# A change to a kernel

A Trainium2 kernel in Tile. Each change is traced through the code before it is run; then its result is given, and at the end why.

## The inputs

From the reference program:

~~~python
D_MODEL = 1024
BATCH = 1
SEQ = 512
DEPTH = 2
DEC_BATCH = 8
DEC_SEQ = 4
PAST_LEN = 256
PAGE_SIZE = 128
MIX = D_MODEL
MIX_A = MIX // 2
H_A = 4
DA = MIX_A // (2 * H_A)
DV_A = 2 * DA
MIX_B = MIX - MIX_A
H_B = 4
DB = MIX_B // H_B
HI = 8
DI = 64
TOPK_MAX = 256
QBLOCK = 128
MIX_C = MIX // 2
MIX_D = MIX - MIX_C
POOL_WINDOWS = (2, 4, 8, 16)
N_POOL_GROUPS = len(POOL_WINDOWS)
C_GROUP = MIX_C // N_POOL_GROUPS
POOL_BUF = max(POOL_WINDOWS) - 1
CHUNK = 128
D_GROUPS = 4
D_GROUP_W = MIX_D // D_GROUPS
D_FF = 4 * D_MODEL
N_EVEN = (DEPTH + 1) // 2
N_ODD = DEPTH // 2
ALPHA = (2 * DEPTH) ** 0.25
BETA = (8 * DEPTH) ** -0.25
EPS = 1e-5
E_SIZES = (2 * H_A * DA, 2 * H_A * DA, H_A * DV_A, H_B * DB, DB, DB, HI * DI, DI, HI)
E_COLS = sum(E_SIZES)
O_COLS = MIX_C + 2 * MIX_D
kernel_name = 'hybrid_diffattn_dsa_pool_sgu_step'
~~~

The reference program's inputs, by name, type and shape:

~~~text
x_prompt: float32 [1, 512, 1024]
x_sample: float32 [8, 4, 1024]
cache_a: float32 [1, 20, 128, 4, 256]
cache_b: float32 [1, 20, 128, 320]
state_pool: float32 [1, 8, 15, 512]
page_table: int32 [8, 2]
w_in_e: float32 [1, 1024, 2888]
lam_e: float32 [1, 4, 64]
subln_g: float32 [1, 128]
w_out_e: float32 [1, 1024, 1024]
w_in_o: float32 [1, 1024, 1536]
w_pool: float32 [1, 4, 128, 128]
pool_scale: float32 [1, 512]
sgu_g: float32 [1, 512]
sgu_b: float32 [1, 512]
w_s: float32 [1, 4, 128, 128]
b_s: float32 [1, 4, 128]
w_out_o: float32 [1, 1024, 1024]
w_mlp1: float32 [2, 1024, 4096]
w_mlp2: float32 [2, 4096, 1024]
ln_g: float32 [2, 2, 1024]
ln_b: float32 [2, 2, 1024]
~~~

## The kernel

This version passes the check below. Parts that the changes do not touch are left out, as marked.

~~~python
import math
from contextlib import ExitStack
import numpy as np
import concourse.bass as bass
import concourse.tile as tile
from concourse import mybir
from concourse._compat import with_exitstack
F32 = mybir.dt.float32
F32R = mybir.dt.float32r
I32 = mybir.dt.int32
AF = mybir.ActivationFunctionType
OP = mybir.AluOpType
AX = mybir.AxisListType
PSUM = bass.MemoryType.PSUM
NEG = -1.0e30
SENT = -3.0e38
BIG = 3.0e38
ALPHA = 4.0 ** 0.25
EPS = 1e-5
LAM_INIT = 0.8 - 0.6 * math.exp(0.0)
TH = (256, 288)
WIN = (2, 4, 8, 16)
SK, SV, SKB, SVB, SKI, SQ, SQB, SQI = 0, 4, 8, 9, 10, 11, 15, 19
WIDE = (1, 2, 4, 5, 6)
# ... lines 25 to 27 left out
def bcast_rows(ap, n):
    return bass.AP(tensor=ap.tensor, offset=ap.offset, ap=[[0, 128], [1, n]])
@with_exitstack
def step(ctx: ExitStack, tc, I, O):
    nc = tc.nc
    V, A, G, PE, SP = nc.vector, nc.scalar, nc.gpsimd, nc.tensor, nc.sync
    consts = ctx.enter_context(tc.tile_pool(name="consts", bufs=1))
    acts = ctx.enter_context(tc.tile_pool(name="acts", bufs=2))
    wp = ctx.enter_context(tc.tile_pool(name="wp", bufs=1))
    psum = ctx.enter_context(tc.tile_pool(name="psum", bufs=1, space=PSUM))
    def pmm():
        p = psum.tile([128, 512], F32, name="mm", bufs=3)
        return p
    def ps_s():
        p = psum.tile([128, 512], F32, name="s", bufs=2)
        return p
    def ps_t():
        p = psum.tile([128, 512], F32, name="t", bufs=2)
        return p
    def ps_o():
        p = psum.tile([128, 512], F32, name="o", bufs=1)
        return p
    NW = 3
    state = {"n": 0, "wide": None, "lo": "G"}
    later = []
    def flush():
        while later:
            later.pop(0)()
    def piece(src, cols=128, parts=1, dma=None):
        raw = wp.tile([128, 8, 128], F32, name="wraw", bufs=2)
# ... lines 58 to 66 left out
        hi = pool.tile([128, 8, 128], F32R, name="whi", bufs=nb)
        lo = pool.tile([128, 8, 128], F32R, name="wlo", bufs=nb)
        e = {"G": G, "V": V}[state["lo"][n % len(state["lo"])]]
        for i in range(parts):
            k = slice(8 // parts * i, 8 // parts * (i + 1))
            (dma or SP).dma_start(raw[:, k, :cols], src[:, k])
            A.activation(hi[:, k], raw[:, k], AF.Copy)
            e.tensor_sub(lo[:, k], raw[:, k], hi[:, k].bitcast(F32))
# ... lines 75 to 78 left out
    def proj(w, x, nk=8, w0=0, x0=0, pivot=None):
        wh, wl = w
        xh, xl = x
        p = pmm()
        o = p[:, :xh.shape[2]]
        for k in range(nk):
            PE.matmul(o, wh[:, w0 + k], xh[:, x0 + k], start=k == 0, stop=False)
            PE.matmul(o, wh[:, w0 + k], xl[:, x0 + k], start=False, stop=False)
            PE.matmul(o, wl[:, w0 + k], xh[:, x0 + k], start=False, stop=k == nk - 1 and pivot is None)
        if pivot is not None:
            PE.matmul(o, pivw, pivot, start=False, stop=True)
        return o
    def act_pair(name, hf):
        h = acts.tile([128, 8, TH[hf]], F32R, name=f"{name}h{hf}", bufs=1)
        l = acts.tile([128, 8, TH[hf]], F32R, name=f"{name}l{hf}", bufs=1)
        return h, l
    jp = consts.tile([128, 128], I32)
    G.iota(jp, pattern=[[1, 128]], base=0, channel_multiplier=-1)
    ident = consts.tile([128, 128], F32)
    V.tensor_scalar(ident, jp, 0.0, None, op0=OP.is_equal)
    ones = consts.tile([128, 128], F32)
    V.memset(ones, 1.0 / 1024.0)
    ones1 = consts.tile([128, 128], F32)
    V.memset(ones1, 1.0)
    pivw = consts.tile([128, 128], F32R)
    A.activation(pivw, ones1, AF.Copy, scale=-1.0 / 128.0)
    epsc = consts.tile([128, 1], F32)
    V.memset(epsc, EPS)
    mhalf = consts.tile([128, 4], F32)
    V.memset(mhalf, -0.5)
    lng = consts.tile([128, 2, 2, 8], F32)
    lnb = consts.tile([128, 2, 2, 8], F32)
    lnba = consts.tile([128, 2, 2, 8], F32)
    def ln_consts():
        SP.dma_start(lng, I["ln_g"])
        SP.dma_start(lnb, I["ln_b"])
        G.tensor_scalar(lnba, lnb, ALPHA, None, op0=OP.mult)
    X = [None, None]
    OA = [None, None]
    p1 = None
    Z = []
    def lnt(name, hf, bufs=1):
        t = (p1 if name != "rl" else state["wide"][0]).tile([128, TH[hf]], F32, name=f"{name}{hf}", bufs=bufs)
        return t
    class Norm:
        def __init__(self, hf, l, i, ps=None):
            self.hf, self.l, self.i = hf, l, i
            self.ps = ps
            self.zh = self.acc = self.q = None
            self.n = 0
        def add(self, m, w, x, **part):
# ... lines 130 to 133 left out
            if self.zh is None:
                self.zh = p1.tile([128, n], F32R, name=f"zh{hf}")
                A.activation(self.zh, z, AF.Copy)
                pv = (self.ps or ps_o)()[:, :n]
                PE.matmul(pv, pivw, self.zh, start=True, stop=True)
                V.tensor_add(z, z, pv)
            self.n += 1
            if self.n == 1:
# ... lines 142 to 144 left out
                return
            e = G if self.i == 0 and self.n < 7 else V
            last = self.acc
            if self.n == 2:
# ... lines 149 to 153 left out
            if self.n == 5:
                A.activation(p1.tile([128, 1], F32, name="warm"), sq[:, 0:1], AF.Sqrt)
        def finish(self, out=None, between=()):
# ... lines 157 to 162 left out
            if 4 * l + 2 * i + hf in WIDE:
                ms, qs = ((self.ps or p)()[:, :n] for p in (ps_t, ps_s))
                PE.matmul(ms, ones, self.acc, start=True, stop=True)
                PE.matmul(qs, ones, self.q, start=True, stop=True)
                mb, t, rb = lnt("mu", hf), lnt("q", hf), lnt("acc", hf)
                A.activation(t, ms, AF.Square)
# ... lines 169 to 176 left out
            else:
                blocks = [0, 128] + [160] * hf
                nb = len(blocks)
                st = (self.ps or ps_s)()
                for b, t0 in enumerate(blocks):
                    PE.matmul(st[:, b:b + 1], self.acc[:, t0:t0 + 128], ones[:, 0:1], start=True, stop=True)
                    PE.matmul(st[:, 3 + b:4 + b], self.q[:, t0:t0 + 128], ones[:, 0:1], start=True, stop=True)
                sb = p1.tile([128, 4, 3], F32, name=f"st{hf}")
                mu, q, r, t = (sb[:, j, :nb] for j in range(4))
# ... lines 186 to 194 left out
                def spread(v, ps, e):
                    o = ps()[:, :n]
                    for b, t0 in enumerate(blocks):
                        d = p1.tile([128, 128], F32, name="dg", bufs=3)
                        if e is A:
                            A.activation(d, ident, AF.Copy, scale=v[:, b:b + 1])
                        else:
                            e.tensor_scalar(d, ident, v[:, b:b + 1], None, op0=OP.mult)
                        if b < 2:
                            PE.matmul(o[:, t0:t0 + 128], ones1, d, start=True, stop=True)
                        else:
                            PE.matmul(o[:, 256:], ones1, d[:, 96:], start=True, stop=True)
                    return o
                mb = lnt("mu", hf)
                A.activation(mb, spread(mu, self.ps or ps_t, A), AF.Copy)
                rb = spread(r, self.ps or ps_s, V)
            if out is None:
                X[hf] = act_pair("xa", hf)
                xh, xl = X[hf]
            for m in range(8):
                g, b = lng[:, l, i, m:m + 1], lnb[:, l, i, m:m + 1]
                zm = z[:, m]
                (G if m % 2 else V).tensor_sub(zm, zm, mb)
                V.scalar_tensor_tensor(zm, zm, g, rb, op0=OP.mult, op1=OP.mult)
                if out is None:
                    A.activation(xh[:, m], zm, AF.Identity, bias=b)
                    V.scalar_tensor_tensor(xl[:, m], zm, b, xh[:, m].bitcast(F32), op0=OP.add, op1=OP.subtract)
                    A.activation(zm, zm, AF.Identity, bias=lnba[:, l, i, m:m + 1], scale=ALPHA)
                else:
                    A.activation(zm, zm, AF.Identity, bias=b)
                    if m % 2 or m == 6:
                        a = m - (m < 6)
                        SP.dma_start(out[:, a:m + 1], z[:, a:m + 1])
# ... lines 228 to 232 left out
    pk = ck.enter_context(tc.tile_pool(name="pk", bufs=1))
    with ExitStack() as c0:
        ce = c0.enter_context(ExitStack())
        pe = ce.enter_context(tc.tile_pool(name="pe", bufs=1, side="right"))
        p0 = c0.enter_context(tc.tile_pool(name="p0", bufs=1))
        NE = 9
        NS = 3
        def etile():
            e = p0.tile([128, 512], F32, name="e", bufs=NE)
            return e
        state["lo"] = "V"
        W0 = piece(I["w_kiw"], 72, dma=A)
        for hf in range(2):
            X[hf] = act_pair("xa", hf)
            n = 1 if hf else 2
            for k in range(0, 8, n):
                raw = etile()[:, :n * TH[hf]].rearrange("p (a b) -> p a b", a=n)
                (A if hf else SP).dma_start(raw, I[f"x{hf}"][:, k:k + n])
                A.activation(X[hf][0][:, k:k + n], raw, AF.Copy)
                V.tensor_sub(X[hf][1][:, k:k + n], raw, X[hf][0][:, k:k + n].bitcast(F32))
        later.append(ln_consts)
        tri = p0.tile([128, 512], F32)
        V.memset(tri[:, :384], 0.0)
        V.tensor_scalar(tri[:, 384:], jp, 0.0, NEG, op0=OP.is_gt, op1=OP.mult)
        pt_i = pe.tile([128, 16], I32)
        SP.dma_start(pt_i, bcast_rows(I["page_table"], 16))
        pt_f = pe.tile([128, 16], F32)
        V.tensor_copy(pt_f, pt_i)
        prow = pe.tile([128, 1], F32)
        G.iota(prow, pattern=[[0, 1]], base=0, channel_multiplier=1, allow_small_or_imprecise_dtypes=True)
        rows = pk.tile([128, 16], I32)
        V.tensor_scalar(rows, pt_f, 128.0, prow, op0=OP.mult, op1=OP.add)
        rows64 = pe.tile([128, 8], I32)
        for g in range(2):
            r_ = slice(64 * g, 64 * g + 64)
            V.tensor_scalar(rows64[r_], pt_f[r_, g::2], 64.0, prow[0:64], op0=OP.mult, op1=OP.add)
        def gather(out, src, i, r=rows):
            G.indirect_dma_start(out=out, out_offset=None, in_=src,
                                 in_offset=bass.IndirectOffsetOnAxis(ap=r[:, i:i + 1], axis=0))
        kx = pe.tile([128, 8, 128], F32)
        def g_kx(s):
            later.append(lambda: gather(kx[:, s], I["cache_i"], s, rows64))
        for s in range(8):
            g_kx(s)
        kvb = pe.tile([128, 8, 2, 256], F32)
        def g_kvb(i):
            later.append(lambda: gather(kvb[:, i // 2, i % 2], I["cache_b"], i))
        for i in range(16):
            g_kvb(i)
        lamr = pe.tile([128, 4, 64], F32)
        SP.dma_start(lamr.rearrange("p a b -> p (a b)"), bcast_rows(I["lam"], 256))
        lscr = pe.tile([128, 64], F32)
        ldot = pe.tile([128, 2], F32)
# ... lines 286 to 289 left out
        nlam = pk.tile([128, 1], F32)
        V.tensor_sub(nlam, ldot[:, 1:2], ldot[:, 0:1])
        V.tensor_scalar(nlam, nlam, -LAM_INIT, None, op0=OP.add)
        g08 = pk.tile([128, 1], F32)
        SP.dma_start(g08, I["subln_g"])
        V.tensor_scalar(g08, g08, 1.0 - LAM_INIT, None, op0=OP.mult)
        S = pk.tile([128, 23, 32], F32)
        wsrc = I["w_in_e"]
        cnt = {"w": 0, "ev": 0}
        def copy_out(out, in_):
            cnt["ev"] += 1
            if cnt["ev"] % 2:
                A.activation(out, in_, AF.Copy)
            else:
                V.tensor_copy(out, in_)
        def eproj(slot, name="e", bufs=NE):
            w = piece(wsrc[cnt["w"]])
            cnt["w"] += 1
            e = p0.tile([128, 512], F32, name=name, bufs=bufs)
            for hf in range(2):
                p = proj(w, X[hf])
                A.activation(e[:, 256 * hf:256 * hf + 256], p[:, :256], AF.Copy)
                if hf:
                    V.tensor_copy(S[:, slot], p[:, 256:])
            return e
        def vproj(slot):
            return eproj(slot, "v", 2)
        def stack_tile():
            t = p0.tile([128, 2, 512], F32R, name="st", bufs=NS)
            return t
        LOW, HIGH = slice(0, 64), slice(64, 128)
        KI = etile()
        KK = pe.tile([128, 2, 512], F32R)
        for hf in range(2):
            p = proj(W0, X[hf])
            c = slice(256 * hf, 256 * hf + 256)
            A.activation(KK[LOW, 0, c], p[LOW, :256], AF.Copy)
            A.activation(KK[HIGH, 0, c], p[LOW, :256], AF.Copy)
# ... lines 328 to 333 left out
        wn = pe.tile([128, 4, 8], F32)
        work = {}
        for qi in (3, 2, 1):
            pt = ps_t()
            PE.transpose(pt[:, :128], KI[:, 128 * qi:128 * qi + 128], ident)
            V.tensor_scalar(wn[:, qi], pt[:, 64:72], float(np.float32(8 ** -0.5)) * 0.125, None, op0=OP.mult)
            work[qi] = pe.tile([128, 128 * (qi + 1)], F32, name=f"wk{qi}")
        def index_scores(qi, c, U):
            L = 128 * (qi + 1)
            wk = work[qi]
            for par in range(2):
                h = 2 * c + par
                s = ps_s()
                for i in range(2):
                    PE.matmul(s[:, :L], U[:, par, 128 * qi:128 * qi + 128], KK[:, i, :L], start=i == 0, stop=i == 1)
                r = p0.tile([128, 512], F32, name="relu", bufs=2)
                A.activation(r[:, :L], s[:, :L], AF.Relu)
                V.scalar_tensor_tensor(wk, r[:, :L], wn[:, qi, h:h + 1], tri[:, 512 - L:] if h == 0 else wk,
                                       op0=OP.mult, op1=OP.add)
        def stacked(U, p, c):
            for par, (own_, other) in enumerate(((LOW, HIGH), (HIGH, LOW))):
                A.activation(U[own_, par, c], p[own_, :256], AF.Copy)
                V.tensor_sub(U[other, par, c], p[own_, :256], U[own_, par, c].bitcast(F32))
        def topk(wk, rounds):
            n = wk.shape[0]
            for _ in range(rounds):
                m8 = pe.tile([128, 8], F32, name="m8", bufs=4)
                V.max(m8[:n], wk)
                V.match_replace(wk, m8[:n], wk, SENT)
            V.tensor_scalar(wk, wk, SENT, NEG, op0=OP.not_equal, op1=OP.mult)
        for c in range(4):
            w = piece(wsrc[cnt["w"]])
            cnt["w"] += 1
            U = stack_tile()
            for hf in range(2):
                p = proj(w, X[hf])
                stacked(U, p, slice(256 * hf, 256 * hf + 256))
                if hf:
                    V.tensor_copy(S[:, SQI + c], p[:, 256:])
            for qi in (3, 2, 1):
                index_scores(qi, c, U)
        state["lo"] = "G"
        m32 = pe.tile([32, 8, 4], F32)
# ... lines 377 to 381 left out
        erep = pe.tile([32, 4, 32], F32)
        V.tensor_copy(erep, ident[:32, None, :32].to_broadcast([32, 4, 32]))
        erepb = pe.tile([32, 8, 4, 4], F32)
# ... lines 385 to 388 left out
        smask = pk.tile([128, 288], F32)
        V.memset(smask[:, :256], 0.0)
        pt = ps_t()
        PE.matmul(pt[:, :32], erepf, m32f, start=True, stop=True)
        V.tensor_copy(smask[:, 256:], pt[:, :32])
        selmb = pe.tile([128, 288], F32)
        def sample_index():
            qis = pe.tile([128, 8, 8, 4], F32)
# ... lines 397 to 401 left out
            pt = ps_t()
            PE.transpose(pt[:32, :128], S[:, SKI], ident)
            wns = pe.tile([32, 8], F32)
            V.tensor_scalar(wns, pt[:32, 64:72], float(np.float32(8 ** -0.5)) * 0.125, None, op0=OP.mult)
            selt = pe.tile([32, 8, 8, 4], F32)
            V.tensor_copy(selt, ident[:32, :32].rearrange("p (s t) -> p s t", t=4)[:, :, None, :]
                          .to_broadcast([32, 8, 8, 4]))
            V.tensor_mul(selt, selt, wns[:, None, :, None].to_broadcast([32, 8, 8, 4]))
            sel = pe.tile([128, 2, 32], F32)
            for st in range(2):
                pt = ps_t()
                PE.transpose(pt[:, :32], selt[:, 4 * st:4 * st + 4].rearrange("p s h t -> p (s h t)"),
                             ident[:32, :32])
                V.tensor_copy(sel[:, st], pt[:, :32])
            rs = []
            for st in range(2):
                d = [ps_s(), ps_s()]
                for s4 in range(4):
                    s = 4 * st + s4
                    for g in range(2):
                        PE.matmul(d[g][32 * s4:32 * s4 + 32, :128],
                                  qis[64 * g:64 * g + 64, s].rearrange("p h t -> p (h t)"),
                                  kx[64 * g:64 * g + 64, s], start=True, stop=True)
                PE.matmul(d[0][:, 128:160], qis[0:64, 4 * st:4 * st + 4].rearrange("p s h t -> p (s h t)"),
                          S[0:64, SKI], start=True, stop=True)
                r = p0.tile([128, 512], F32, name="relu", bufs=2)
                A.activation(r[:, 0:128], d[0][:, :128], AF.Relu)
                A.activation(r[:, 256:288], d[0][:, 128:160], AF.Relu)
                A.activation(r[:, 128:256], d[1][:, :128], AF.Relu)
                rs.append(r)
            sc = ps_t()
            for st in range(2):
                PE.matmul(sc[:32, :288], sel[:, st], rs[st][:, :288], start=st == 0, stop=st == 1)
            wks = pe.tile([32, 296], F32)
            V.memset(wks[:, 288:], SENT)
            V.memset(wks[:, 288:295], BIG)
            V.tensor_copy(wks[:, :256], sc[:32, :256])
            V.tensor_add(wks[:, 256:288], sc[:32, 256:288], m32f)
            return wks
        def sample_select(wks):
            topk(wks[:, :295], 9)
            pt = ps_t()
            PE.matmul(pt[:, :288], erepb.rearrange("p a b c -> p (a b c)"), wks[:, :288], start=True, stop=True)
            A.activation(selmb, pt[:, :288], AF.Copy)
        def soft(s, L, mask, scale, name, sums, pool=p0):
            sm = pool.tile([128, 512 if pool is p0 else 288], F32, name=name, bufs=2 if pool is p0 else 1)
            nb = pool.tile([128, 1], F32, name="nb", bufs=4)
            V.tensor_tensor_reduce(out=sm[:, :L], in0=s, in1=mask, scale=-scale, scalar=BIG,
                                   op0=OP.add, op1=OP.min, accum_out=nb)
            A.activation(sm[:, :L], sm[:, :L], AF.Exp, bias=nb, scale=-1.0, accum_out=sums)
            return sm
        def rms_rows(o, r1, n, w, pool=p0):
            on = pool.tile([128, n, 128], F32, name="on" + w, bufs=1)
            V.tensor_mul(on, o, r1[:, :, None].to_broadcast([128, n, 128]))
            sq = pool.tile([128, n, 128], F32, name="relu", bufs=2)
            A.activation(sq, on, AF.Square)
            ss = pool.tile([128, n], F32, name="ss" + w)
            V.tensor_reduce(ss, sq, axis=AX.X, op=OP.add)
            V.tensor_scalar(ss, ss, 1.0 / 128.0, EPS, op0=OP.mult, op1=OP.add)
            G.tensor_tensor(ss, ss, mhalf[:, :n], op=OP.pow)
            V.tensor_mul(on, on, ss[:, :, None].to_broadcast([128, n, 128]))
            return on
        for hf in range(2):
            OA[hf] = act_pair("ha", hf)
        def split_to(hf, ktile, cols, src, scale=None):
            oh, ol = OA[hf]
            c0_, c1_ = cols
            hi, lo = oh[:, ktile, c0_:c1_], ol[:, ktile, c0_:c1_]
            if scale is not None:
                A.activation(hi, src, AF.Copy, scale=scale)
                V.scalar_tensor_tensor(lo, src, scale, hi.bitcast(F32), op0=OP.mult, op1=OP.subtract)
            else:
                A.activation(hi, src, AF.Copy)
                V.tensor_sub(lo, src, hi.bitcast(F32))
        def diff_head(h):
            q = eproj(SQ + h)
            k = eproj(SK + h)
            v = vproj(SV + h)
            SP.dma_start(O["a_p"][h, 0], k)
            SP.dma_start(O["a_p"][h, 1], v)
            return q, k, v
        VN = {}
        def diff_values(h):
            pt = ps_t()
            for j in range(4):
                PE.transpose(pt[:, 128 * j:128 * j + 128], QKV[h][2][:, 128 * j:128 * j + 128], ident)
            VN[h] = p0.tile([128, 4, 128], F32, name="vn", bufs=2)
            A.activation(VN[h].rearrange("p a b -> p (a b)"), pt, AF.Copy)
        def diff_attn(h, qis):
            q, k, _ = QKV[h]
            n = len(qis)
            sums = p0.tile([128, 2, 4], F32, name="sums", bufs=2)
            o = ps_o()
            for i, qi in enumerate(qis):
                L = 128 * (qi + 1)
                e = []
                s2 = None
                for m in range(2):
                    if L > 256 or m == 0:
                        s2 = ps_s()
                    s = s2[:, 256:] if L <= 256 and m else s2
                    PE.matmul(s[:, :L], q[64 * m:64 * m + 64, 128 * qi:128 * qi + 128], k[64 * m:64 * m + 64, :L],
                              start=True, stop=True)
                    e.append(soft(s[:, :L], L, tri[:, 512 - L:], 0.125, f"sm{m}", sums[:, m, i:i + 1]))
                c = p0.tile([128, 1], F32, name="c", bufs=2)
                V.reciprocal(c, sums[:, 1, i:i + 1])
                V.scalar_tensor_tensor(c, c, nlam, sums[:, 0, i:i + 1], op0=OP.mult, op1=OP.mult)
                V.scalar_tensor_tensor(e[0][:, :L], e[1][:, :L], c, e[0][:, :L], op0=OP.mult, op1=OP.add)
                pt = ps_t()
                for j in range(qi + 1):
                    PE.transpose(pt[:, 128 * j:128 * j + 128], e[0][:, 128 * j:128 * j + 128], ident)
                at = p0.tile([128, 512], F32, name="at", bufs=2)
                copy_out(at[:, :L], pt[:, :L])
                for j in range(qi + 1):
                    PE.matmul(o[:, 128 * i:128 * i + 128], at[:, 128 * j:128 * j + 128], VN[h][:, j],
                              start=j == 0, stop=j == qi)
            r1 = p0.tile([128, 4], F32, name="r1", bufs=2)
            V.reciprocal(r1[:, :n], sums[:, 0, :n])
            on = rms_rows(o[:, :128 * n].rearrange("p (a b) -> p a b", a=n), r1[:, :n], n, "")
            pt = ps_t()
            for i in range(n):
                PE.transpose(pt[:, 128 * i:128 * i + 128], on[:, i], ident)
            for i in range(0, n, 2):
                split_to(qis[i] // 2, h, (0, 256), pt[:, 128 * i:128 * i + 256], g08)
        def sparse_block(qi, QB, KB, vbn):
            L = 128 * (qi + 1)
            mask = tri[:, 384:] if qi == 0 else work[qi]
            o = ps_o()
            for h in range(4):
                s = ps_s()
                PE.matmul(s[:, :L], QB[h][:, 128 * qi:128 * qi + 128], KB[:, :L], start=True, stop=True)
                su = p0.tile([128, 1], F32, name="su", bufs=2)
                e = soft(s[:, :L], L, mask, float(np.float32(128 ** -0.5)), f"sm{h % 2}", su)
                V.reciprocal(su, su)
                V.tensor_scalar(e[:, :L], e[:, :L], su, None, op0=OP.mult)
                pt = ps_t()
                for j in range(qi + 1):
                    PE.transpose(pt[:, 128 * j:128 * j + 128], e[:, 128 * j:128 * j + 128], ident)
                at = p0.tile([128, 512], F32, name="at", bufs=2)
                copy_out(at[:, :L], pt[:, :L])
                for j in range(qi + 1):
                    PE.matmul(o[:, 128 * h:128 * h + 128], vbn[:, j], at[:, 128 * j:128 * j + 128],
                              start=j == 0, stop=j == qi)
            oh, ol = OA[qi // 2]
            c0_ = 128 * (qi % 2)
            ov = o.rearrange("p (a b) -> p a b", a=4)
            hi, lo = oh[:, 4:8, c0_:c0_ + 128], ol[:, 4:8, c0_:c0_ + 128]
            A.activation(hi, ov, AF.Copy)
            V.tensor_sub(lo, ov, hi.bitcast(F32))
        QKV = {}
        B = {}
        def sparse_proj():
            B["K"] = eproj(SKB)
            v = vproj(SVB)
            SP.dma_start(O["b_p"][0], B["K"])
            SP.dma_start(O["b_p"][1], v)
            B["Q"] = [eproj(SQB + h) for h in range(4)]
            pt = ps_t()
            for j in range(4):
                PE.transpose(pt[:, 128 * j:128 * j + 128], v[:, 128 * j:128 * j + 128], ident)
            B["V"] = p0.tile([128, 4, 128], F32, name="vbn")
            A.activation(B["V"].rearrange("p a b -> p (a b)"), pt, AF.Copy)
        vsn = pk.tile([32, 5, 128], F32)
        def new_values(a, n):
            pt = ps_t()
            for i in range(n):
                j = a + i
                PE.transpose(pt[:32, 128 * i:128 * i + 128], S[:, SV + j if j < 4 else SVB], ident)
            V.tensor_copy(vsn[:, a:a + n].rearrange("p a b -> p (a b)"), pt[:32, :128 * n])
        def to_oa(ktile, n, src, scale):
            oh, ol = OA[1]
            hi, lo = oh[:, ktile:ktile + n, 256:], ol[:, ktile:ktile + n, 256:]
            i = src.rearrange("p (a b) -> p a b", a=n)
            if scale is not None:
                A.activation(hi, i, AF.Copy, scale=scale)
                V.scalar_tensor_tensor(lo, i, scale, hi.bitcast(F32), op0=OP.mult, op1=OP.subtract)
            else:
                A.activation(hi, i, AF.Copy)
                V.tensor_sub(lo, i, hi.bitcast(F32))
        def sample_sparse():
            z = stack_tile().bitcast(F32).rearrange("p a (b c d) -> p (a b) c d", b=2, c=2)
            G.memset(z, 0.0)
            def own(i):
                t = z[:, i]
                return bass.AP(tensor=t.tensor, offset=t.offset, ap=[list(t.ap[0]), [144, 2], [32, 4], [4, 4], [1, 4]])
            qz, attz = z[:, 2], (z[:, 0], z[:, 1])
            for q in range(2):
                V.tensor_copy(own(2)[:, q], S[:, SQB:SQB + 4, :].rearrange("p h (a q t) -> p q a h t", q=2, t=4)[:, q])
            sc = ps_s()
            strips = [slice(32 * a, 32 * a + 32) for a in range(4)]
            for q in range(2):
                for r_ in strips:
                    PE.matmul(sc[r_, 256:288], qz[:, q, r_], S[:, SKB], start=q == 0, stop=q == 1)
            for q in range(2):
                for a, r_ in enumerate(strips):
                    PE.matmul(sc[r_, :256], qz[:, q, r_], kvb[:, 2 * a + q, :, :128], start=q == 0, stop=q == 1)
            su = p0.tile([128, 1], F32, name="su", bufs=2)
            e = soft(sc[:, :288], 288, selmb, float(np.float32(128 ** -0.5)), "sm0", su)
            V.reciprocal(su, su)
            V.tensor_scalar(e[:, :288], e[:, :288], su, None, op0=OP.mult)
            pt = ps_t()
            for g in range(2):
                PE.transpose(pt[:, 128 * g:128 * g + 128], e[:, 128 * g:128 * g + 128], ident)
            PE.transpose(pt[:32, 256:384], e[:, 256:288], ident)
            atn = p0.tile([32, 128], F32, name="atn")
            V.tensor_copy(atn, pt[:32, 256:384])
            for g in range(2):
                for q in range(2):
                    copy_out(own(g)[:, q], pt[:, 128 * g:128 * g + 128].rearrange("p (a q h t) -> p q a h t", q=2, h=4,
                                                                                  t=4)[:, q])
            o = ps_o()
            for i in range(4):
                q, g = i // 2, i % 2
                for a, r_ in enumerate(strips):
                    PE.matmul(o[r_, :128], attz[g][:, q, r_], kvb[:, 2 * a + q, g, 128:], start=i == 0, stop=False)
            for r_ in strips:
                PE.matmul(o[r_, :128], atn[:, r_], vsn[:, 4], start=False, stop=True)
            ot = p0.tile([128, 128], F32, name="ot")
            A.activation(ot, o[:, :128], AF.Copy)
            pt = ps_t()
            PE.transpose(pt[:, :128], ot, ident)
            oh, ol = OA[1]
            v = pt[:, :128].rearrange("p (s h t) -> p h s t", h=4, t=4)
            hi, lo = (x[:, 4:8, 256:].rearrange("p h (s t) -> p h s t", t=4) for x in (oh, ol))
            A.activation(hi, v, AF.Copy)
            V.tensor_sub(lo, v, hi.bitcast(F32))
        def run(tok):
            k, x = tok[0], tok[1:]
            if k == "T":
                topk(work[int(x)], 16)
            elif tok == "PS":
                sparse_proj()
            elif k == "P":
                QKV[int(x)] = diff_head(int(x))
            elif k == "V":
                diff_values(int(x))
            elif k == "A":
                diff_attn(int(x[0]), {"": range(4), "a": (0, 1), "b": (2, 3)}[x[1:]])
            elif tok == "SI":
                B["w"] = sample_index()
            elif tok == "SS":
                sample_select(B["w"])
            elif tok == "SX":
                flush()
                new_values(4, 1)
                sample_sparse()
            elif k == "S":
                sparse_block(int(x), B["Q"], B["K"], B["V"])
            elif k == "L":
                state["lo"] = x
            elif tok == "D":
                next(B["sd"], None)
            elif k == "O":
                out_sparse(int(x))
            elif k == "+":
                j, hf = int(x[0]), "ab".index(x[1])
                if j not in W or x[2:] == "r":
                    W[j] = piece(I["w_out_e"][0, j])
                for i in range(2):
                    N[hf].add(2 * j + i, W[j], OA[hf], nk=4, w0=4 * i)
            elif k == "F":
                N["ab".index(x)].finish()
            else:
                raise ValueError(tok)
        for tok in ORDER1.split():
            run(tok)
        SP.dma_start(O["kv_s"], S[:, 0:11])
        ce.close()
        p1 = ctx.enter_context(tc.tile_pool(name="p1", bufs=1, side="right", reuse_waits="tile"))
        for hf in range(2):
            z = p1.tile([128, 8, TH[hf]], F32, name=f"z{hf}")
            SP.dma_start(z, I[f"x{hf}"])
            Z.append(z)
        pd = c0.enter_context(tc.tile_pool(name="pd", bufs=1, side="right", reuse_waits="tile"))
        def own(t):
            return bass.AP(tensor=t.tensor, offset=t.offset, ap=[list(t.ap[0]), [32, 4], [132, 8], [1, 4]])
        def pages(src):
            out = []
            n = 0
            for t_ in ("xah0", "xal0", "xah1", "xal1"):
                t = acts.tile([128, 4, 512], F32, name=t_, bufs=1)
                for i in range(4):
                    gather(t[:, i], I[src], n + i)
                n += 4
                out.append(t)
            return out
        def sample_diff():
            new_values(0, 4)
            attz = []
            for i in range(2):
                t = stack_tile().bitcast(F32).rearrange("p a (b c d) -> p (a b) c d", b=4, c=4)
                G.memset(t, 0.0)
                attz.append(t)
            qz = attz[0]
            V.tensor_copy(own(qz), S[:, SQ:SQ + 4, :].rearrange("p h (s t) -> p h s t", t=4))
            kpg = pages("cache_k")
            sums = pd.tile([128, 2], F32, name="ssums")
            e = []
            for j in range(2):
                r_ = slice(64 * j, 64 * j + 64)
                sc = pmm()
                for h in range(4):
                    PE.matmul(sc[32 * h:32 * h + 32, 256:288], S[r_, SQ + h], S[r_, SK + h], start=True, stop=True)
                for s in range(8):
                    for h in range(4):
                        PE.matmul(sc[32 * h:32 * h + 32, :256], qz[r_, s, h],
                                  kpg[s // 2][r_, s % 2 * 2:s % 2 * 2 + 2, 128 * h:128 * h + 128],
                                  start=s == 0, stop=s == 7)
                e.append(soft(sc[:, :288], 288, smask, 0.125, f"sm{j}", sums[:, j:j + 1], pd))
                yield
            vpg = pages("cache_v")
            cc = pd.tile([128, 1], F32, name="c")
            V.reciprocal(cc, sums[:, 1:2])
            V.scalar_tensor_tensor(cc, cc, nlam, sums[:, 0:1], op0=OP.mult, op1=OP.mult)
            V.scalar_tensor_tensor(e[0], e[1], cc, e[0], op0=OP.mult, op1=OP.add)
            pt = pmm()
            for g in range(2):
                PE.transpose(pt[:, 128 * g:128 * g + 128], e[0][:, 128 * g:128 * g + 128], ident)
            PE.transpose(pt[:32, 256:384], e[0][:, 256:288], ident)
            atn = pd.tile([32, 128], F32)
            V.tensor_copy(atn, pt[:32, 256:384])
            for g in range(2):
                copy_out(own(attz[g]), pt[:, 128 * g:128 * g + 128].rearrange("p (h s t) -> p h s t", h=4, t=4))
            yield
            o = pmm()
            for i in range(16):
                for h in range(4):
                    PE.matmul(o[32 * h:32 * h + 32, :128], attz[i % 2][:, i // 2, h],
                              vpg[i // 4][:, i % 4, 128 * h:128 * h + 128], start=i == 0, stop=False)
            for h in range(4):
                PE.matmul(o[32 * h:32 * h + 32, :128], atn[:, 32 * h:32 * h + 32], vsn[:, h], start=False, stop=True)
            yield
            r1 = pd.tile([128, 1], F32, name="r1s")
            V.reciprocal(r1, sums[:, 0:1])
            on = rms_rows(o[:, None, :128], r1, 1, "s", pd)
            pt = pmm()
            PE.transpose(pt[:, :128], on[:, 0], ident)
            to_oa(0, 4, pt[:, :128], g08)
        def out_sparse(j):
            w = piece(I["w_out_e"][1, j])
            for hf in range(2):
                for i in range(2):
                    p = proj(w, OA[hf], 4, 4 * i, 4)
                    z = Z[hf][:, 2 * j + i]
                    V.scalar_tensor_tensor(z, z, ALPHA, p, op0=OP.mult, op1=OP.add)
        B["sd"] = sample_diff()
        W = {}
        N = Norm(0, 0, 0, pmm), Norm(1, 0, 0)
        for tok in ORDER2.split():
            run(tok)
    ck.close()
    for tok in ORDER3.split():
        run(tok)
    def mlp(l, out=None):
        for c in range(4):
            W = [piece(I["w_mlp1"][l, 8 * c + m]) for m in range(8)]
            H = [None, None]
            for hf in range(2):
                H[hf] = act_pair("ha", hf)
                for m in range(8):
                    p = proj(W[m], X[hf])
                    t = lnt("rl", hf, 2)
                    A.activation(t, p, AF.Relu)
                    V.tensor_mul(t, t, t)
                    A.activation(H[hf][0][:, m], t, AF.Copy)
                    V.tensor_sub(H[hf][1][:, m], t, H[hf][0][:, m].bitcast(F32))
            W = [piece(I["w_mlp2"][l, c, m]) for m in range(8)]
            for hf in range(2):
                norm = Norm(hf, l, 1)
                for m in range(8):
                    if c < 3:
                        V.tensor_add(Z[hf][:, m], Z[hf][:, m], proj(W[m], H[hf]))
                    else:
                        norm.add(m, W[m], H[hf])
                if c == 3:
                    norm.finish(out=out[hf] if out else None)
    cw = ExitStack()
    state["wide"] = cw.enter_context(tc.tile_pool(name="w0", bufs=1, reuse_waits="tile")), 7
    state["lo"] = "G"
    state["n"] = 0
    mlp(0)
    cw.close()
    with ExitStack() as c1:
        p2 = c1.enter_context(tc.tile_pool(name="p2", bufs=1, reuse_waits="tile"))
        state["wide"] = p2, 1
        state["n"] = 0
        state["lo"] = "VG"
        wsm = p2.tile([128, 4, 128], F32)
        SP.dma_start(wsm, I["w_s"])
        G.affine_select(wsm, wsm, pattern=[[0, 4], [1, 128]], base=0, channel_multiplier=-1,
                        compare_op=OP.is_ge, fill=0.0)
        wpl = p2.tile([128, 4, 128], F32)
        SP.dma_start(wpl, I["w_pool"])
        psc = p2.tile([128, 4], F32)
        SP.dma_start(psc, I["pool_scale"])
        bsb = p2.tile([128, 4, 128], F32)
        SP.dma_start(bsb.rearrange("p a b -> p (a b)"), bcast_rows(I["b_s"], 512))
        sgg = p2.tile([128, 512], F32)
        SP.dma_start(sgg, bcast_rows(I["sgu_g"], 512))
        sgb = p2.tile([128, 512], F32)
        SP.dma_start(sgb, bcast_rows(I["sgu_b"], 512))
        wss = p2.tile([32, 4, 32], F32)
        G.memset(wss, 0.0)
        for s in range(8):
            SP.dma_start(wss[4 * s:4 * s + 4, :, 4 * s:4 * s + 4], I["w_s"][0:4, :, 0:4])
        G.affine_select(wss, wss, pattern=[[0, 4], [1, 32]], base=0, channel_multiplier=-1,
                        compare_op=OP.is_ge, fill=0.0)
        rcnt = p2.tile([128, 4, 16], F32)
# ... lines 810 to 813 left out
        xe = p2.tile([128, 4, 16 + 512], F32)
        V.memset(xe[:, :, :16], 0.0)
        xs = p2.tile([128, 4, 8, 19], F32)
        SP.dma_start(xs[:, :, :, 0:15], I["state"])
        C = [act_pair("ha", hf) for hf in range(2)]
        def norm_rows(src, out, n):
            st6 = p2.tile([128, 6], F32, name="st6", bufs=2)
            mv = p2.tile([128, 2], F32, name="mv", bufs=2)
            V.bn_stats(st6[:n], src)
            V.bn_aggr(mv[:n], st6[:n])
            rs = p2.tile([128, 1], F32, name="rs", bufs=2)
            V.tensor_scalar(rs[:n], mv[:n, 1:2], EPS, None, op0=OP.add)
            G.tensor_tensor(rs[:n], rs[:n], mhalf[:n, 0:1], op=OP.pow)
            V.tensor_scalar(out, src, mv[:n, 0:1], rs[:n], op0=OP.subtract, op1=OP.mult)
            e = G if n == 128 else V
            e.tensor_mul(out, out, sgg[:n])
            e.tensor_add(out, out, sgb[:n])
        def in_proj(w, hf):
            return proj(w, X[hf])
        def vu_tile(hf):
            t = p2.tile([128, 288], F32, name="vu", bufs=8)[:, :TH[hf]]
            return t
        def gelu(w, hf):
            t = vu_tile(hf)
            A.activation(t, proj(w, X[hf]), AF.Gelu_apprx_tanh)
            return t
        def vnorm(hf, vt):
            out = []
            for b in range(2):
                pt = ps_t()
                for g in range(4):
                    PE.transpose(pt[:, 128 * g:128 * g + 128], vt[g][:, 128 * b:128 * b + 128], ident)
                vn = p2.tile([128, 512], F32, name="vnn", bufs=4)
                norm_rows(pt, vn, 128)
                out.append(vn)
            return out
        def vmix(vns):
            out = []
            for vn in vns:
                p = ps_s()
                for g in range(4):
                    PE.matmul(p[:, 128 * g:128 * g + 128], vn[:, 128 * g:128 * g + 128], wsm[:, g],
                              start=True, stop=True)
                t = p2.tile([128, 4, 128], F32, name="gt", bufs=4)
                V.tensor_add(t, p.rearrange("p (a b) -> p a b", a=4), bsb)
                out.append(t)
            return out
        def sample_gate(vt):
# ... lines 862 to 864 left out
            vns = p2.tile([32, 512], F32)
            norm_rows(pt[:32], vns, 32)
            SP.dma_start(O["v_s"], vns)
            p = ps_s()
            for g in range(4):
                PE.matmul(p[:, 32 * g:32 * g + 32], vns[:, 128 * g:128 * g + 128], wss[:, g], start=True, stop=True)
            gs = p2.tile([128, 4, 8, 4], F32)
            for g in range(4):
# ... lines 873 to 875 left out
        def pooling(wt, g, hf):
# ... lines 877 to 880 left out
            pl = p2.tile([128, 288], F32, name="pl", bufs=8)[:, :TH[hf]]
            src, off, step_ = xe[:, g], base, 1
            while step_ < w:
                need = 256 + (w - 2 * step_)
                a = p2.tile([128, 272], F32, name="wa", bufs=2)
# ... lines 886 to 891 left out
            if hf == 0:
                t = p2.tile([128, 16], F32, name="wh", bufs=2)
                V.tensor_mul(t, src[:, off:off + 16], rcnt[:, g])
                V.tensor_sub(pl[:, :16], t, xe[:, g, 16:32])
            if hf:
# ... lines 897 to 899 left out
                while step_ < w:
                    need = 4 + (w - 2 * step_)
                    a = p2.tile([128, 8, 19], F32, name="wb", bufs=2)
# ... lines 903 to 910 left out
        def poolmix(hf, pls):
            for g, pl in enumerate(pls):
                q = ps_s()[:, :TH[hf]]
                PE.matmul(q, wpl[:, g], pl, start=True, stop=True)
                hi, lo_ = C[hf][0][:, g], C[hf][1][:, g]
                A.activation(hi, q, AF.Copy, scale=psc[:, g:g + 1])
                V.scalar_tensor_tensor(lo_, q, psc[:, g:g + 1], hi.bitcast(F32),
                                       op0=OP.mult, op1=OP.subtract)
        def gating(hf, us, gt):
            for g, u in enumerate(us):
                for b in range(2):
                    V.tensor_mul(u[:, 128 * b:128 * b + 128], u[:, 128 * b:128 * b + 128], gt[b][:, g])
                if hf:
                    V.tensor_mul(u[:, 256:], u[:, 256:], gt[2][:, g].rearrange("p s t -> p (s t)"))
                A.activation(C[hf][0][:, 4 + g], u, AF.Copy)
                V.tensor_sub(C[hf][1][:, 4 + g], u, C[hf][0][:, 4 + g].bitcast(F32))
        H2 = range(2)
        W = [piece(I["w_in_o"][8 + g]) for g in range(4)]
# ... lines 929 to 931 left out
        for g in range(4):
            W = piece(I["w_in_o"][g])
            for hf in H2:
                pl[hf].append(pooling(W, g, hf))
            if g < 2:
                vn[g] = vnorm(g, vt[g])
        us = [[], []]
        gt = [None, None]
        for g in range(4):
            W = piece(I["w_in_o"][4 + g])
            for hf in H2:
                us[hf].append(gelu(W, hf))
            if g < 2:
                gt[g] = vmix(vn[g])
                poolmix(g, pl[g])
            if g == 1:
                gt[1].append(sample_gate(vt[1]))
        for hf in H2:
            gating(hf, us[hf], gt[hf])
        SP.dma_start(O["pool_p"], xe[:, :, 16 + 497:])
        SP.dma_start(O["pool_s"], xs[:, :, :, 4:19])
    state["wide"] = ctx.enter_context(tc.tile_pool(name="w1", bufs=1, reuse_waits="tile")), 7
# ... lines 954 to 956 left out
    W = []
    for m in range(8):
        W.append(piece(I["w_out_o"][m]))
        nA.add(m, W[m], C[0])
        if m < 1:
# ... lines 962 to 965 left out
_OUT = {"y0": (128, 8, 256), "y1": (128, 8, 288), "a_p": (4, 2, 128, 512), "b_p": (3, 128, 512), "kv_s": (128, 11, 32),
        "pool_p": (128, 4, 15), "pool_s": (128, 4, 8, 15), "v_s": (32, 512)}
def _tiles(w, order=None):
    n = w.shape[1] // 128
    return w.reshape(8, 128, n, 128).transpose(2, 1, 0, 3)
def _feat(x):
    return x.T.reshape(8, 128, -1).transpose(1, 0, 2)
def _layout(i):
# ... lines 974 to 978 left out
    t = _tiles(w[:, :2816])
    q, k, v, qb, kb, vb, qi = (t[0:4], t[4:8], t[8:12], t[12:16], t[16:17], t[17:18], t[18:22])
    parts = [qi]
    for x in ORDER1.split():
        if x == "PS":
# ... lines 984 to 1014 left out
def kernel(**inputs):
# ... lines 1016 to 1019 left out
    I = {n: nc.dram_tensor("in_" + n, a.shape, mybir.dt.from_np(a.dtype), kind="ExternalInput").ap()
         for n, a in d.items()}
    O = {n: nc.dram_tensor("out_" + n, s, F32, kind="ExternalOutput").ap() for n, s in _OUT.items()}
    with tile.TileContext(nc, schedule_with_timeline_sim=True) as tc:
        step(tc, I, O)
    r = run_bass_kernel_spmd(nc, [{"in_" + n: a for n, a in d.items()}], core_ids=[0]).results[0]
# ... lines 1026 to 1040 left out
~~~

## The check

Each version is built for the chip and then run in the instruction-level simulator with its race detector on. The run must end, and the outputs must be finite and agree with the reference within bounds. A version can fail by a data race, a semaphore race, a deadlock, NaN or inf, wrong values, a read of memory that it has not written, or a refusal by the build. The simulator fills memory that was never written with NaN and refuses most reads of bytes that still belong to an earlier tile. Tile gives a tile its slot at its first write; tiles of one tag take their slots in the order in which the code first writes them, while other ready work may be reordered; a deadlock over slots is found when the kernel is built.

## Change 1, to the kernel above

~~~diff
--- before.py
+++ after.py
@@ -494,15 +494,12 @@
             o = ps_o()
             for i, qi in enumerate(qis):
                 L = 128 * (qi + 1)
-                e = []
-                s2 = None
+                s = ps_s()
+                s = s, s[:, 256:] if L <= 256 else ps_s()
                 for m in range(2):
-                    if L > 256 or m == 0:
-                        s2 = ps_s()
-                    s = s2[:, 256:] if L <= 256 and m else s2
-                    PE.matmul(s[:, :L], q[64 * m:64 * m + 64, 128 * qi:128 * qi + 128], k[64 * m:64 * m + 64, :L],
-                              start=True, stop=True)
-                    e.append(soft(s[:, :L], L, tri[:, 512 - L:], 0.125, f"sm{m}", sums[:, m, i:i + 1]))
+                    r_ = slice(64 * m, 64 * m + 64)
+                    PE.matmul(s[m][:, :L], q[r_, 128 * qi:128 * qi + 128], k[r_, :L], start=True, stop=True)
+                e = [soft(s[m][:, :L], L, tri[:, 512 - L:], 0.125, f"sm{m}", sums[:, m, i:i + 1]) for m in range(2)]
                 c = p0.tile([128, 1], F32, name="c", bufs=2)
                 V.reciprocal(c, sums[:, 1, i:i + 1])
                 V.scalar_tensor_tensor(c, c, nlam, sums[:, 0, i:i + 1], op0=OP.mult, op1=OP.mult)
~~~

### Trace

1. The diff, in order. One hunk, inside `diff_attn`.
- `e = []` and `s2 = None` go, and so does the branch that allocated `s2` inside the `m` loop.
- New: `s = ps_s()`, then `s = s, s[:, 256:] if L <= 256 else ps_s()`. It touches PSUM tag "s" (bufs=2, each tile [128, 512] F32, one 2 KiB bank).
- The `m` loop now holds only the two matmuls. Operands are `q[r_, ...]` and `k[r_, :L]` with `r_` = 0:64, then 64:128.
- Both `soft` calls move after both matmuls, in a list comprehension over `m`. Tags "sm0", "sm1", "nb" and "sums" are unchanged in name and shape.

2. How does the assignment parse? A conditional binds tighter than the tuple comma, so it is the pair `(s, s[:, 256:] if L <= 256 else ps_s())`. The right side is evaluated with the old `s`, the tile. For L = 128 and 256 the pair is one tile and its upper half; for L = 384 and 512 it is two tiles. `s[m][:, :L]` at m = 1, L = 256 is columns 256 to 511, and at L = 128 columns 256 to 383. Both stay inside the bank and are disjoint from m = 0's columns 0 to L-1. Indices are sound.

3. Is anything read before it is written? `soft` for m reads `s[m][:, :L]`, and matmul m wrote exactly those columns with `start=True, stop=True`. `e[0]` and `e[1]` come from the list in order, as the later `scalar_tensor_tensor` expects. `sums[:, m, i:i + 1]` is written for both m before `V.reciprocal(c, sums[:, 1, i:i + 1])`. The comprehension reads `s`, `L` and `sums` at the moment it is built, so no late binding arises. Closed.

4. Can the slots of tag "s" deadlock? At qi = 2 (L = 384), the first tile takes a slot at matmul m = 0 and the second at matmul m = 1, with both slots held at once. The readers are the `soft` reductions, which need only `sm0`, `sm1`, `nb` and `sums`, none of which waits on a third "s" tile. At qi = 3 the first matmul waits until qi = 2's first tile has been read by `V.tensor_tensor_reduce`, which has no dependence on qi = 3. At qi = 0 and 1 one tile is held. No cycle is visible.

5. `sm0` and `sm1` have two slots each, `nb` four. Per qi one `sm0`, one `sm1` and two `nb` are taken, as before the change, in the same order of first writes. The reuse at qi = 2 waits for qi = 0's `e[0]` transposes and `e[1]` combination, which lie earlier in the code. Closed.

6. Do the `start=True` flags of two groups in one bank hurt the values? For L <= 256 the second matmul's start clears the bank's written bits in all four quadrants. The first group is a single matmul already complete in itself, and nothing accumulates onto it later. Only bits are cleared, not data. As far as values in issue order go, columns 0 to L-1 survive.

7. Which rows of the array do the two matmuls use? m = 0 has its operands on partitions 0:64, so K = 64 on row groups 0 and 1. m = 1 has 64:128, so row groups 2 and 3. Both outputs cover 128 partitions, all four quadrants. They are therefore two different row tiles of the array.

8. Take qi = 0, L = 128. The queue of the tensor engine receives, back to back: matmul A, rows 0:64, into bank B columns 0 to 127; then matmul B, rows 64:128, into bank B columns 256 to 383. What orders the two writes? No element is shared, and both are on the same engine, so only queue order stands between them. The Trainium skill's tensor engine page says that matmuls on distinct row groups run concurrently, starting about 4 ns apart. Starting and ending in program order does not keep their streams apart.

9. Is concurrent writing to one bank allowed, with disjoint columns? The PSUM page of the Trainium skill says that different row tiles may not access the same bank at the same time, that software must see to it, and that two such writes into one bank and quadrant raise a collision: an error at four or more fp32 columns per matmul. Here there are 128 or 256 columns and four shared quadrants. Disjoint columns do not help, since bank and quadrant together are the unit.

10. Did the removed order supply what is missing now? Before, between the two matmuls stood `soft` for m = 0, whose `V.tensor_tensor_reduce` reads `s2` columns 0 to L-1. Tile serializes a same-bank pair of two different engines within one tensor, so matmul m = 1 waited for that VectorE read, and the read waited for matmul m = 0. The chain matmul, read, matmul kept the row tiles apart. The change moves both reads after both matmuls, so the chain is gone. Tile adds nothing between two tensor engine instructions beyond queue order, which suffices except across row tiles.

11. Could another instruction land between the two? The tile is the same and no second engine touches it before both matmuls. Some other ready tensor work might be scheduled between them, which could delay B, but nothing requires that. The pair is unordered in dependence terms whatever the schedule.

12. Is the case reached? The branch runs for qi = 0 and 1, in `diff_attn` with `range(4)` or `(0, 1)`. `ORDER1` is left out, but each head's rows 0 to 255 can come only through these two index sets. So it happens twice per head, eight times in all. For qi = 2 and 3 the two tiles are live together and lie in different banks, so those trips are clean.

13. How does the neighbouring code treat the same geometry? `sample_index` splits rows 0:64 and 64:128 over `d = [ps_s(), ps_s()]`, one tile per row half. `sample_diff` takes a fresh `pmm()` for each j. In `sample_sparse` the K = 32 matmul with `atn` shares rows with the K = 128 ones before it, a different situation.

14. Operand legality: K = 64 operands start at partitions 0 and 64 on both sides, outputs are F32 within one bank, and each VectorE reduction has one PSUM input (`in1` is SBUF). No refusal follows from the printed lines.

15. Weighing. Values in issue order, slots, initialization and legality all close. One fault remains: at L <= 256 two row tiles write one bank with nothing but queue order between them, on every build of those trips. The forecast is a data race of the PSUM bank kind, met at the first `diff_attn` with qi = 0. The remaining doubt is whether the detector treats two writes from the tensor queue as ordered.

Verdict before the run: it fails with a data race (chance of passing: 10 in 100).

### Result

The version failed with a data race.

~~~text
PsumBankConflict: PSUM bank conflict (core 0): PE WRITE(s_923) and the earlier PE WRITE(s_923) both use PSUM bank 5, partitions 0-31, and nothing orders them: the earlier instruction is PE instruction #439 and engine PE is only synchronized with PE instructions through #412. PSUM collision: two Tensor Engine matmuls from different row tiles (stationary operands at SBUF partitions 0 and 64, tiling mode 64x128) write the same PSUM bank quadrant (partitions 0-127 and 0-127) without ordering. The PE array runs different row tiles of one tiling mode concurrently; on trn2 this is NRT error 1004 (PSUM_COLLISION) at 4 or more fp32 columns per matmul and silently wrong sums at 1-2 columns.
Prior Instruction I-924 :  PE Matmult out=[dt.float32@s_923_set:[[512, 128], [1, 128]]] in=[dt.float32@e_792_set:[[512, 64], [1, 128]], dt.float32@e_726_set:[[512, 64], [1, 128]]] start_tensor_calc=True stop_tensor_calc=True tile_size=(64, 128) tile_position=(0, 0) 
Current Instruction I-925 :  PE Matmult out=[dt.float32@s_923_set+256:[[512, 128], [1, 128]]] in=[dt.float32@e_792_set+32768:[[512, 64], [1, 128]], dt.float32@e_726_set+32768:[[512, 64], [1, 128]]] start_tensor_calc=True stop_tensor_calc=True tile_size=(64, 128) tile_position=(64, 0)  update:S[PE_49]+=4
~~~

## Trying a fix

Step 10 found it: PE instruction #439, I-924, at tile_position (0, 0), and I-925, at (64, 0) and offset +256, both write s_923 in bank 5 with no VectorE read between. Each row tile needs its own PSUM tile at every L; no other printed place pairs them so.

~~~diff
--- before.py
+++ after.py
@@ -495,6 +495,5 @@
             for i, qi in enumerate(qis):
                 L = 128 * (qi + 1)
-                s = ps_s()
-                s = s, s[:, 256:] if L <= 256 else ps_s()
+                s = ps_s(), ps_s()
                 for m in range(2):
                     r_ = slice(64 * m, 64 * m + 64)
~~~

Every qi now writes two live tiles of tag "s", which lie in different banks, so the two row tiles never meet in one. Tag "s" keeps its two slots and PSUM its eight banks. The L = 128 and 256 trips now hold both slots, as L = 384 and 512 did already; both are freed by the reductions, which need no third tile. Left is the risk of a slot cycle or hidden fault in another order of issue. Chance of passing: 93 in 100.

The patched version passed the check.

The pass confirms that two tiles of tag "s" at every `qi` remove the conflict, and that holding both slots at L = 128 and 256 leads to no deadlock; it says nothing of a chip, where the patched version was not run. The patch cures the fault and makes neither matmul wait for the other; at L <= 256 the second now waits for the last use of the earlier tile in its own slot. It gives up the sharing of one bank there, so those trips leave no "s" slot free for the next one while both tiles are held.

## Why change 1 failed

The rule that decides is in the Trainium skill's PSUM page and again in the message: different row tiles may not write one bank at once, and software must order them. Before the change, the VectorE read in `soft` of m = 0 held the second matmul back. A chip would be harmed too: both sources give error 1004 from 4 fp32 columns on, and these pairs write 128 or 256 (not run on a chip).

The trace in hindsight. The forecast of a data race was right, and steps 7 to 10 decided it. Recounted: at L = 128 the second output is columns 256 to 383, which matches the offset of 256 in the message. Step 12's "eight times in all" needs the token strings, which are left out: two pairs per head over heads 0 to 3 give eight only if each head runs rows 0 to 255 once. Step 15's doubt "whether the detector treats two writes from the tensor queue as ordered" is settled: for two row tiles of one tiling mode it does not. Step 4's finding of no slot cycle agrees with the failing build having produced a program; the patched version, which holds two tiles at every `qi`, was built and passed as well.

To carry over. When a change regroups matmuls from different row tiles of one tiling mode (here operands that start at partitions 0 and 64), check whether their outputs share a PSUM bank and quadrant, and whether an access by another engine that was removed or moved was what ordered them; disjoint columns do not help.
